# Mix-projection panels: new PSUM bank assignment and a reordered q/k panel schedule on the tensor and scalar engines

A Trainium2 kernel in raw Bass, reviewed for correctness before it was run.

## The reference

~~~python
import math
import jax, jax.numpy as jnp
from jax import lax
import numpy as np
D_MODEL = 1024
BATCH = 1
SEQ = 512
DEPTH = 1
POOL_WIDTH = D_MODEL // 2
POOL_WINDOWS = (2, 4, 8, 16)
N_POOL_GROUPS = len(POOL_WINDOWS)
POOL_GROUP = POOL_WIDTH // N_POOL_GROUPS
HEAD_DIM = 64
N_HEADS = (D_MODEL // 2) // HEAD_DIM
N_KV = 2
HEADS_PER_KV = N_HEADS // N_KV
Q_WIDTH = N_HEADS * HEAD_DIM
KV_WIDTH = N_KV * HEAD_DIM
CMP_STRIDE = 16
CMP_BLOCK = 2 * CMP_STRIDE
CMP_HIDDEN = 4 * HEAD_DIM
SLC_BLOCK = 64
N_SELECT = 16
WINDOW = 512
Q_BLOCK = SLC_BLOCK
ALIBI_MAX = 8.0
MIX_SIZES = (POOL_WIDTH, Q_WIDTH, KV_WIDTH, KV_WIDTH, KV_WIDTH, KV_WIDTH, KV_WIDTH, KV_WIDTH, 3 * N_HEADS, 2 * D_MODEL)
MIX_IN = sum(MIX_SIZES)
V_SLOTS = (3, 5, 7)
D_FF = 2816
ALPHA = (2.0 * DEPTH) ** 0.25
BETA = (8.0 * DEPTH) ** -0.25
LN_EPS = 1e-5
NEG = -1e30
FORCE = 1e9
kernel_name = 'hybrid_pool_nsa_macaron_block'
def layer_norm(x, g, b):
    xf = x.astype(jnp.float32)
    mu = jnp.mean(xf, axis=-1, keepdims=True)
    var = jnp.mean(jnp.square(xf - mu), axis=-1, keepdims=True)
    return ((xf - mu) * lax.rsqrt(var + LN_EPS) * g + b).astype(x.dtype)
def swiglu(h, w_in, w_out):
    gate, up = jnp.split(h @ w_in, 2, axis=-1)
    return (jax.nn.silu(gate) * up) @ w_out
def masked_softmax(s, mask):
    p = jax.nn.softmax(jnp.where(mask, s, NEG), axis=-1)
    return jnp.where(mask, p, 0.0)
def alibi_slopes(n_heads):
    return (2.0 ** (-ALIBI_MAX * np.arange(1, n_heads + 1) / n_heads)).astype(np.float32)
def cmp_to_slc_overlap(n_cmp, n_slc):
    start = np.arange(n_cmp)[:, None] * CMP_STRIDE
    blk = np.arange(n_slc)[None, :] * SLC_BLOCK
    return ((start < blk + SLC_BLOCK) & (start + CMP_BLOCK > blk)).astype(np.float32)
def pool_mixer(u, pool_w, pool_scale):
    b_, s_, p_ = u.shape
    uf = u.astype(jnp.float32)
    cs = jnp.concatenate([jnp.zeros((b_, 1, p_), jnp.float32), jnp.cumsum(uf, axis=1)], axis=1)
    t = jnp.arange(s_)
    means = []
    for gi, w in enumerate(POOL_WINDOWS):
        csg = cs[:, :, gi * POOL_GROUP:(gi + 1) * POOL_GROUP]
        lo = jnp.maximum(t + 1 - w, 0)
        cnt = (t + 1 - lo).astype(jnp.float32)
        means.append((csg[:, 1:] - csg[:, lo]) / cnt[None, :, None])
    pooled = jnp.stack(means, axis=2)
    delta = (pooled - uf.reshape(b_, s_, N_POOL_GROUPS, POOL_GROUP)).astype(u.dtype)
    mixed = jnp.einsum('bsgc,gcd->bsgd', delta, pool_w)
    return mixed.reshape(b_, s_, p_) * pool_scale
def compress(k, pos, w1, w2):
    b_, g_, s_, d_ = k.shape
    kc = k.reshape(b_, g_, s_ // CMP_STRIDE, CMP_STRIDE, d_)
    blocks = jnp.concatenate([kc[:, :, :-1], kc[:, :, 1:]], axis=3) + pos
    blocks = blocks.reshape(b_, g_, -1, CMP_BLOCK * d_)
    return jax.nn.gelu(blocks @ w1) @ w2
def nsa_attention(q, k_cmp, v_cmp, k_slc, v_slc, k_win, v_win, g_nsa,
                  cmp_pos_k, cmp_k_w1, cmp_k_w2, cmp_pos_v, cmp_v_w1, cmp_v_w2):
    b_, s_, _ = q.shape
    dt = q.dtype
    f32 = jnp.float32
    q = (q * HEAD_DIM ** -0.5).reshape(b_, s_, N_KV, HEADS_PER_KV, HEAD_DIM).transpose(0, 2, 3, 1, 4)
    to_kv = lambda a: a.reshape(b_, s_, N_KV, HEAD_DIM).transpose(0, 2, 1, 3)
    k_cmp, v_cmp, k_slc, v_slc, k_win, v_win = [to_kv(a) for a in (k_cmp, v_cmp, k_slc, v_slc, k_win, v_win)]
    gates = jax.nn.sigmoid(g_nsa).reshape(b_, s_, N_KV, HEADS_PER_KV, 3).transpose(0, 2, 3, 1, 4)
    kc = compress(k_cmp, cmp_pos_k, cmp_k_w1, cmp_k_w2)
    vc = compress(v_cmp, cmp_pos_v, cmp_v_w1, cmp_v_w2)
    n_cmp = kc.shape[2]
    n_slc = s_ // SLC_BLOCK
    n_sel = min(N_SELECT, n_slc)
    ks_blk = k_slc.reshape(b_, N_KV, n_slc, SLC_BLOCK, HEAD_DIM)
    vs_blk = v_slc.reshape(b_, N_KV, n_slc, SLC_BLOCK, HEAD_DIM)
    pad = ((0, 0), (0, 0), (WINDOW, 0), (0, 0))
    kw_pad = jnp.pad(k_win, pad)
    vw_pad = jnp.pad(v_win, pad)
    slopes = jnp.asarray(alibi_slopes(N_HEADS)).reshape(N_KV, HEADS_PER_KV)[None, :, :, None, None]
    cmp_end = jnp.arange(n_cmp) * CMP_STRIDE + CMP_BLOCK - 1
    overlap = jnp.asarray(cmp_to_slc_overlap(n_cmp, n_slc))
    bi = jnp.arange(b_)[:, None, None, None]
    gi = jnp.arange(N_KV)[None, :, None, None]
    blk_ids = jnp.arange(n_slc)
    in_blk = jnp.arange(SLC_BLOCK)
    win_off = jnp.arange(WINDOW + Q_BLOCK) - WINDOW
    m_sel = n_sel * SLC_BLOCK
    def query_block(qb):
        q0 = qb * Q_BLOCK
        t = q0 + jnp.arange(Q_BLOCK)
        qq = lax.dynamic_slice_in_dim(q, q0, Q_BLOCK, axis=3)
        dist = (t[:, None] - cmp_end[None, :]).astype(f32)
        s = jnp.einsum('bghqd,bgnd->bghqn', qq, kc, preferred_element_type=f32)
        p_cmp = masked_softmax(s - slopes * dist, dist >= 0)
        o_cmp = jnp.einsum('bghqn,bgnd->bghqd', p_cmp.astype(dt), vc)
        imp = jnp.einsum('bghqn,nj->bgqj', p_cmp, overlap)
        cur = t // SLC_BLOCK
        forced = (blk_ids[None, :] == 0) | (blk_ids[None, :] == cur[:, None]) | (blk_ids[None, :] == cur[:, None] - 1)
        future = blk_ids[None, :] > cur[:, None]
        score = jnp.where(future, NEG, jnp.where(forced, FORCE, imp))
        _, idx = lax.top_k(score, n_sel)
        k_sel = ks_blk[bi, gi, idx].reshape(b_, N_KV, Q_BLOCK, m_sel, HEAD_DIM)
        v_sel = vs_blk[bi, gi, idx].reshape(b_, N_KV, Q_BLOCK, m_sel, HEAD_DIM)
        pos = (idx[..., None] * SLC_BLOCK + in_blk).reshape(b_, N_KV, Q_BLOCK, m_sel)
        dist = (t[:, None] - pos).astype(f32)[:, :, None]
        s = jnp.einsum('bghqd,bgqmd->bghqm', qq, k_sel, preferred_element_type=f32)
        p = masked_softmax(s - slopes * dist, dist >= 0)
        o_slc = jnp.einsum('bghqm,bgqmd->bghqd', p.astype(dt), v_sel)
        kw = lax.dynamic_slice_in_dim(kw_pad, q0, WINDOW + Q_BLOCK, axis=2)
        vw = lax.dynamic_slice_in_dim(vw_pad, q0, WINDOW + Q_BLOCK, axis=2)
        sp = q0 + win_off
        dist = t[:, None] - sp[None, :]
        valid = (dist >= 0) & (dist < WINDOW) & (sp[None, :] >= 0)
        s = jnp.einsum('bghqd,bgkd->bghqk', qq, kw, preferred_element_type=f32)
        p = masked_softmax(s - slopes * dist.astype(f32), valid)
        o_win = jnp.einsum('bghqk,bgkd->bghqd', p.astype(dt), vw)
        g = lax.dynamic_slice_in_dim(gates, q0, Q_BLOCK, axis=3)
        return g[..., 0:1] * o_cmp + g[..., 1:2] * o_slc + g[..., 2:3] * o_win
    out = lax.map(query_block, jnp.arange(s_ // Q_BLOCK))
    return out.transpose(1, 0, 4, 2, 3, 5).reshape(b_, s_, Q_WIDTH)
def token_mixer(h, w_mix_in, pool_w, pool_scale, cmp_pos_k, cmp_k_w1, cmp_k_w2, cmp_pos_v, cmp_v_w1, cmp_v_w2,
                w_branch_a, w_branch_b, w_mix_out):
    z = h @ w_mix_in
    splits = np.cumsum(MIX_SIZES)[:-1].tolist()
    u_pool, q, k_cmp, v_cmp, k_slc, v_slc, k_win, v_win, g_nsa, g_br = jnp.split(z, splits, axis=-1)
    y_a = pool_mixer(u_pool, pool_w, pool_scale) @ w_branch_a
    y_b = nsa_attention(q, k_cmp, v_cmp, k_slc, v_slc, k_win, v_win, g_nsa,
                        cmp_pos_k, cmp_k_w1, cmp_k_w2, cmp_pos_v, cmp_v_w1, cmp_v_w2) @ w_branch_b
    g_a, g_b = jnp.split(jax.nn.sigmoid(g_br), 2, axis=-1)
    return (g_a * y_a + g_b * y_b) @ w_mix_out
def setup_inputs(seed: int = 0) -> dict:
    key = jax.random.key(seed)
    keys = jax.random.split(key, 40)
    cnt = [0]
    def nrm(shape, scale):
        k = keys[cnt[0]]
        cnt[0] += 1
        return jax.random.normal(k, shape, jnp.float32) * scale
    L, D = DEPTH, D_MODEL
    col_scale = np.concatenate([np.full((n,), BETA if i in V_SLOTS else 1.0) for i, n in enumerate(MIX_SIZES)])
    col_scale = jnp.asarray((col_scale * D ** -0.5).astype(np.float32))
    return {
        'x': nrm((BATCH, SEQ, D), 1.0),
        'c': nrm((BATCH, D), 1.0),
        'ln_in_g': 1.0 + nrm((D,), 0.02),
        'ln_in_b': nrm((D,), 0.02),
        'w_ada': nrm((L, D, 9 * D), D ** -0.5),
        'b_ada': nrm((L, 9 * D), 0.02),
        'ffn1_w_in': nrm((L, D, 2 * D_FF), D ** -0.5),
        'ffn1_w_out': nrm((L, D_FF, D), BETA * D_FF ** -0.5),
        'ln1_g': 1.0 + nrm((L, D), 0.02),
        'ln1_b': nrm((L, D), 0.02),
        'w_mix_in': nrm((L, D, MIX_IN), 1.0) * col_scale,
        'pool_w': nrm((L, N_POOL_GROUPS, POOL_GROUP, POOL_GROUP), POOL_GROUP ** -0.5),
        'pool_scale': 1.0 + nrm((L, POOL_WIDTH), 0.1),
        'cmp_pos_k': nrm((L, CMP_BLOCK, HEAD_DIM), 0.02),
        'cmp_k_w1': nrm((L, CMP_BLOCK * HEAD_DIM, CMP_HIDDEN), (CMP_BLOCK * HEAD_DIM) ** -0.5),
        'cmp_k_w2': nrm((L, CMP_HIDDEN, HEAD_DIM), CMP_HIDDEN ** -0.5),
        'cmp_pos_v': nrm((L, CMP_BLOCK, HEAD_DIM), 0.02),
        'cmp_v_w1': nrm((L, CMP_BLOCK * HEAD_DIM, CMP_HIDDEN), (CMP_BLOCK * HEAD_DIM) ** -0.5),
        'cmp_v_w2': nrm((L, CMP_HIDDEN, HEAD_DIM), CMP_HIDDEN ** -0.5),
        'w_branch_a': nrm((L, POOL_WIDTH, D), BETA * POOL_WIDTH ** -0.5),
        'w_branch_b': nrm((L, Q_WIDTH, D), BETA * Q_WIDTH ** -0.5),
        'w_mix_out': nrm((L, D, D), BETA * D ** -0.5),
        'ln2_g': 1.0 + nrm((L, D), 0.02),
        'ln2_b': nrm((L, D), 0.02),
        'ffn2_w_in': nrm((L, D, 2 * D_FF), D ** -0.5),
        'ffn2_w_out': nrm((L, D_FF, D), BETA * D_FF ** -0.5),
        'ln3_g': 1.0 + nrm((L, D), 0.02),
        'ln3_b': nrm((L, D), 0.02),
    }
def reference(x, c, ln_in_g, ln_in_b, w_ada, b_ada, ffn1_w_in, ffn1_w_out, ln1_g, ln1_b,
              w_mix_in, pool_w, pool_scale, cmp_pos_k, cmp_k_w1, cmp_k_w2, cmp_pos_v, cmp_v_w1, cmp_v_w2,
              w_branch_a, w_branch_b, w_mix_out, ln2_g, ln2_b, ffn2_w_in, ffn2_w_out, ln3_g, ln3_b):
    x = layer_norm(x, ln_in_g, ln_in_b)
    c_act = jax.nn.silu(c)
    for l in range(DEPTH):
        ada = (c_act @ w_ada[l] + b_ada[l]).reshape(c.shape[0], 3, 3, D_MODEL)
        mod = lambda i, j: ada[:, i, j][:, None, :]
        h = x * (1.0 + mod(0, 1)) + mod(0, 0)
        x = layer_norm(ALPHA * x + 0.5 * mod(0, 2) * swiglu(h, ffn1_w_in[l], ffn1_w_out[l]), ln1_g[l], ln1_b[l])
        h = x * (1.0 + mod(1, 1)) + mod(1, 0)
        y = token_mixer(h, w_mix_in[l], pool_w[l], pool_scale[l], cmp_pos_k[l], cmp_k_w1[l], cmp_k_w2[l],
                        cmp_pos_v[l], cmp_v_w1[l], cmp_v_w2[l], w_branch_a[l], w_branch_b[l], w_mix_out[l])
        x = layer_norm(ALPHA * x + mod(1, 2) * y, ln2_g[l], ln2_b[l])
        h = x * (1.0 + mod(2, 1)) + mod(2, 0)
        x = layer_norm(ALPHA * x + 0.5 * mod(2, 2) * swiglu(h, ffn2_w_in[l], ffn2_w_out[l]), ln3_g[l], ln3_b[l])
    return x
_drawn_inputs = setup_inputs
def setup_inputs(seed=0):
    import zlib
    import numpy as np
    out = dict(_drawn_inputs(seed))
    spreads = {}
    factors = {'ln_in_g': 2.737,
     'ln_in_b': 2.95,
     'b_ada': 4.96,
     'ln1_g': 2.98,
     'ln1_b': 2.849,
     'pool_scale': 5.365,
     'cmp_pos_k': 8.0,
     'cmp_k_w1': 8.0,
     'cmp_k_w2': 8.0,
     'cmp_pos_v': 22.978,
     'cmp_v_w1': 2.961,
     'cmp_v_w2': 2.676,
     'ln2_g': 2.809,
     'ln2_b': 2.878,
     'ln3_g': 7.892,
     'ln3_b': 8.716}
    for name, (base, spread) in spreads.items():
        noise = np.random.default_rng([zlib.crc32(name.encode()), seed]).standard_normal(out[name].shape)
        drawn = base * np.exp(spread * noise) if base else spread * noise
        out[name] = __import__('jax').numpy.asarray(drawn.astype(out[name].dtype))
    for name, factor in factors.items():
        out[name] = (out[name] * factor).astype(out[name].dtype)
    return out
~~~

## The kernel before

This version passed the check below.

Parts that the change does not touch are left out, as marked.

~~~python
import math
from contextlib import ExitStack
import numpy as np
import concourse.bass as bass
from concourse import mybir
F32 = mybir.dt.float32
F32R = mybir.dt.float32r
ALU = mybir.AluOpType
ACT = mybir.ActivationFunctionType
AX = mybir.AxisListType
P = 128
D = 1024
T = 512
KT = D // P
TT = T // P
F = 2816
FT = F // P
HEADS, HEAD = 8, 64
GROUPS = 2
HPG = HEADS // GROUPS
STRIDE = 16
N_CMP = T // STRIDE - 1
CPAD = 32
HID_T = 2
PAIRS = 16
WINDOWS = (2, 4, 8, 16)
NEG = -1e30
EPS = 1e-5
ALPHA = 2.0 ** 0.25
GELU_A, GELU_B = math.sqrt(2.0 / math.pi), 0.044715
OUT_SPLIT = (8, 7, 7)
IN_PANELS = 2 * FT
OUT_PANELS = 3 * KT
MIX = ["kc", "vc", "u0", "u1", "u2", "u3", "gate", "q0", "q1", "q2", "q3", "kslc", "kwin",
       "vslc", "vwin", "poolw"]
MIX8 = [n for n in MIX if n != "poolw"]
B_FFN1 = 0
B_MIX = B_FFN1 + IN_PANELS + OUT_PANELS
B_BRANCH = B_MIX + len(MIX)
B_MIXOUT = B_BRANCH + 3 * KT
B_FFN2 = B_MIXOUT + KT
N_PANELS = B_FFN2 + IN_PANELS + OUT_PANELS
assert B_MIX % 4 == 0 and B_FFN2 % 4 == 0
C_BADA, C_LNG, C_LNB, C_PSCALE, C_C = 0, 72, 104, 136, 140
N_COLS = 148
LNS = 4
P_OFF = [0, 128, 384, 768]
P_LEN = 1280
PAIR_UNITS = [(j, br) for j in range(HPG) for br in range(2)]
NPU = len(PAIR_UNITS)
TURNS = [(0, (0, 1)), (1, (0, 1)), (2, (0,)), (2, (1,)), (3, (0,)), (3, (1,))]
TURN_BANK = [4, 5, 7]
PT_T = 3 * P
PT_LEN = 13 * P
O_BANK = 6
FIRST = 6
FIRST_LOADS = [("p", 0), ("a", 0), ("a", 1), ("p", 1), ("a", 2), ("a", 3), ("p", 2), ("a", 4), ("a", 5), ("p", 3),
               ("a", 6), ("a", 7), ("p", 4), ("p", 5), ("p", 6)]
FIRST_SPLITS = [[1], [2], [3], [4], [], [5], [6], []]
AHEAD = 2
POOL_NORM = 5
LAST_ORDER = [0, 1, 5, 2, 3, 6, 4, 7]
SBUF_BASE = 16512
O_X = SBUF_BASE
O_HHI = O_X + 4 * KT * T
O_HLO = O_HHI + 4 * KT * T
O_RAW = O_HLO + 4 * KT * T
O_WHI = O_RAW + 2 * 4096
O_WLO = O_WHI + 4 * 4096
O_ADARAW = O_WLO + 4 * 4096
O_ACC = O_ADARAW + 3 * 2048
O_SCR = O_ACC + 3 * 4096
O_REGION = O_SCR + 4 * 2048
O_CONST = O_REGION + 2 * FT * 4 * T
def loads_of(p):
    return p // 2 + 1 + min(max((p - B_MIX) // 2 + 1, 0), FIRST // 2)
def need(eng, sem, value):
    if not isinstance(value, int) or value > 0:
        eng.wait_ge(sem, value)
def build(nc, xT, cols, ada_w, ada1, ffn_in, ffn_out, mix_w, pool_w, branch_w, mixout_w,
          w1, w2, pos, ident_in, dist_in, cbias_in, cmask_in, icnt_in, out):
    with ExitStack() as ctx:
        def at(name, shape, offset, dt=F32):
            return nc.alloc_sbuf_tensor_at(name, shape, dt, offset=offset)
        ctx.enter_context(nc.sbuf_tensor("whole", [P, 53200], F32))
        X = at("X", [P, KT, T], O_X)
# ... lines 87 to 99 left out
        R = O_REGION
# ... lines 101 to 104 left out
        first_b = at("first_b", [P, 8], R + 89600)
        qT = at("qT", [P, 4, T], R)
        kT = at("kT", [P, 2, T], R + 8192)
        V = at("V", [P, 2, TT, P], R + 12288)
        vT = at("vT", [P, 2, T], R + 16384)
        w1v = at("w1v", [P, PAIRS, 256], R)
        blocks = at("blocks", [P, 4 * 512 + 1], R + 20480)
        PT = at("PT", [P, 2, 2, PT_LEN], O_ADARAW)
# ... lines 113 to 121 left out
        G = at("G", [P, TT, 24], R + 55808)
# ... lines 123 to 137 left out
        VC = at("VC", [P, P], o + 1024)
# ... lines 139 to 142 left out
        posv = at("posv", [P, 2, PAIRS], o + 2688)
        w2s = at("w2s", [P, 2, HID_T, HEAD], o + 2816)
        icnt = at("icnt", [P, 4, 16], o + 3840)
        kcB = at("kcB", [P, 2 * N_CMP], o + 4096)
# ... lines 147 to 150 left out
        psum = ctx.enter_context(nc.psum_tensor("psum", [P, 8, T], F32))
        def bank(n, w=T):
            return psum[:, n, 0:w]
        def sem(name):
            return ctx.enter_context(nc.semaphore(name))
# ... lines 156 to 210 left out
        act_split = sem("act_split")
        kv_blocks = sem("kv_blocks")
        act_evac = sem("act_evac")
        pool_delta = sem("pool_delta")
        pool_hi_done = sem("pool_hi_done")
# ... lines 216 to 255 left out
        ADA_BASE = {1: 0, "mix": 48, 2: 96}
        N_ADA = {1: 6, "mix": 6, 2: 2}
        ADA_CHUNK = {1: 2, "mix": 5, 2: 8}
        ADA_SLOT = {1: [0, 0, 0], "mix": [16, 16, 16], 2: [32, 32, 32]}
        def ada_slot_count(phase, step, q):
            per = 2 if N_ADA[phase] == 6 else 1
            return ADA_SLOT[phase][q % 3] + per * step + q // 3 + 1
        def in_base(n):
            return B_FFN1 if n == 1 else B_FFN2
        def chunk_base(n):
            return 0 if n == 1 else FT
        @block.sync
        def _(sp):
# ... lines 269 to 277 left out
            def feed_forward(n):
# ... lines 279 to 297 left out
                with sp.Fori(0, 2) as it:
                    for m4 in range(4):
                        off = 0
                        for j, kn in enumerate(OUT_SPLIT):
                            i = 3 * m4 + j
                            panel(ob + 12 * it + i,
# ... lines 304 to 318 left out
            k8 = 0
            for i, name in enumerate(MIX):
                p = B_MIX + i
                if name == "poolw":
                    panel(p, pool_w[:, :], width=512, slot=p % 2)
                elif i < FIRST:
                    need(sp, split_done, p - 1)
                    at_ = 0
                    while at_ < KT:
                        k, m = divmod(KT * i + at_, FIRST)
                        n = min(FIRST - m, KT - at_)
                        sp.dma_start(raw[:, p % 2, at_ * P:(at_ + n) * P].rearrange("p (m c) -> p m c", c=P),
                                     mix_w[m:m + n, :, k * P:(k + 1) * P].rearrange("m p c -> p m c")).then_inc(
# ... lines 332 to 353 left out
            feed_forward(2)
            for i, m in enumerate(LAST_ORDER):
                sp.wait_ge(x_scaled, 8 * 3 + i + 1)
                sp.dma_start(out[m, :, :], X[:, m, :]).then_inc(out_stored, 16)
            sp.wait_ge(out_stored, 16 * KT)
        @block.gpsimd
        def _(gp):
# ... lines 361 to 367 left out
            def splits(start, end):
                head, tail = -(-start // 4), end // 4
                if head >= tail:
                    for p in range(start, end):
                        split(p, p % 4)
                    return
                for p in range(start, 4 * head):
                    split(p, p % 4)
# ... lines 376 to 395 left out
            for L, end in ((1, B_MIX), (2, B_FFN2)):
                if L == 1:
                    splits(0, end + 3)
                if L == 2:
                    splits(start, B_MIX + MIX.index("kwin") + 1)
                    gp.wait_ge(mixc_landed, 16 * 5)
                    alibi(0)
                    splits(B_MIX + MIX.index("kwin") + 1, B_BRANCH)
                    normalize(0)
                    alibi(1)
# ... lines 406 to 428 left out
        def _(pe):
            def product(o_, wslot, kk, xh, xl, first, last):
                ws = slice(kk * P, (kk + 1) * P)
                pe.matmul(o_, w_hi[:, wslot, ws], xh, start=first, stop=False)
                pe.matmul(o_, w_hi[:, wslot, ws], xl, start=False, stop=False)
                return pe.matmul(o_, w_lo[:, wslot, ws], xh, start=False, stop=last)
            def panel_over_h(p, wslot, b, h_wait=None):
                pe.wait_ge(split_done, p + 1)
                for k in range(KT):
# ... lines 438 to 440 left out
                ins.then_inc(panels_used, 1)
            def turn_modulation(s, b, taken):
                need(pe, ada_taken, taken)
                for m in range(8):
                    ins = pe.transpose(psum[:, b + m // 4, (m % 4) * P:(m % 4) * P + P],
# ... lines 446 to 489 left out
            def norm_stats(L):
                def columns(b, part, src):
                    for t in range(TT):
                        col = 4 * t + 2 * part
                        ins = pe.matmul(psum[:, b, col:col + 2], src[:, t * P:(t + 1) * P], inv[:, :],
                                        start=True, stop=True)
                    return ins
                pe.wait_ge(s_added, 6 * L)
                columns(2, 0, scr[:, 0, :])
# ... lines 499 to 510 left out
            def feed_forward(n):
                base, cb = in_base(n), chunk_base(n)
                def chunk(it, c2, b, taken=None):
                    c = 2 * it + c2
                    need(pe, hidden_made, cb + c - 1 if taken is None else taken)
                    for gu in range(2):
                        panel_over_h(base + 2 * c + gu, 2 * c2 + gu, b + gu)
                h0 = 0 if n == 1 else 16
                for i in range(FIRST * KT):
                    k, m = divmod(i, FIRST)
                    if m == 0:
                        if n == 1 and k + AHEAD < KT:
# ... lines 523 to 545 left out
                def out_tiles(it):
                    for m4 in range(4):
                        m = 4 * it + m4
                        if it == 0 and m4 < N_ADA[n] // 2:
                            turn_modulation(m4, 6, ada0 + m4)
                        if not isinstance(it, int) or m >= 2:
                            pe.wait_ge(z_done, zb + m - 1)
                        k = 0
                        for j, kn in enumerate(OUT_SPLIT):
                            i = 3 * m4 + j
                            pe.wait_ge(split_done, ob + 12 * it + i + 1)
                            if it == 0 and m4 == 0:
                                pe.wait_ge(act_split, cb + k + kn)
                            for kk in range(kn):
                                ins = product(bank(4 + m4 % 2), i % 4, kk, act_hi[:, k, :],
                                              act_lo[:, k, :], k == 0, k == FT - 1)
                                k += 1
                            ins.then_inc(panels_used, 1)
                out_tiles(0)
                out_tiles(1)
                pe.wait_ge(ada_taken, ada0 + N_ADA[n] // 2)
                norm_stats(1 if n == 1 else 3)
            pe.wait_ge(memset_done, 1)
            first_norm()
            first_norm_columns()
            first_modulation_rows(0)
            pe.wait_ge(ident_landed, 16)
            first_norm_row(0)
            first_norm_row(1)
            first_modulation_cols(0)
            first_modulation_rows(1)
            feed_forward(1)
            pidx = {name: B_MIX + i for i, name in enumerate(MIX)}
            def k8_panel(name):
                n = MIX8.index(name)
                if n < KT:
                    pe.wait_ge(kv_blocks, 4 * (n - FIRST + 1))
                else:
                    pe.wait_ge(act_evac, n - 3)
                p = pidx[name]
                panel_over_h(p, p % 4, n % 2)
            for i in range(FIRST * KT):
                k, m = divmod(i, FIRST)
                if m == 0:
                    pe.wait_ge(h_split, 8 + k + 1)
                if i % 8 == 0:
                    pe.wait_ge(split_done, B_MIX + i // 8 + 1)
                ins = product(bank(m), (B_MIX + i // 8) % 4, i % 8, h_hi[:, k, :], h_lo[:, k, :], k == 0, k == KT - 1)
                if i % 8 == 7:
                    ins.then_inc(panels_used, 1)
            k8_panel("gate")
            pe.wait_ge(mixc_landed, 16 * 5)
            pe.wait_ge(kv_blocks, 8)
            pe.wait_ge(act_evac, 1)
            for i in range(PAIRS):
                half = i // 8
                for kv in range(2):
                    first = 512 * (2 * kv + half) + 64 * (i % 8) + half
                    ins = pe.matmul(psum[64 * kv:64 * kv + 64, 2, 0:256], blocks[:, first:first + 64],
                                    (w1k, w1v)[kv][:, i, :], start=(i == 0), stop=(i == PAIRS - 1))
            ins.then_inc(cmp_hidden, 1)
            pe.wait_ge(act_evac, 4)
            for t in range(TT):
                ins = pe.transpose(psum[:, 4, P * t:P * t + P], vT[:, 0, t * P:(t + 1) * P], ident[:, :])
            ins.then_inc(gates_T, 1)
            k8_panel("q0")
            k8_panel("q1")
            pe.wait_ge(cmp_act, 1)
            for kt in range(HID_T):
                ins = pe.transpose(psum[:, 3, P * kt:P * kt + P], scr[:, 0, P * kt:P * kt + P], ident[:, :])
            ins.then_inc(cmp_turned, 1)
            k8_panel("q2")
            pe.wait_ge(const_landed, 16 * 3)
            pe.wait_ge(cmp_hidden_T, 1)
            for g in range(GROUPS):
                for kt in range(HID_T):
                    pe.matmul(psum[64 * g:64 * g + 64, 2, 0:N_CMP], w2s[:, 0, kt, :],
                              hidden[:, 2 * kt, 32 * g:32 * g + N_CMP], start=(kt == 0), stop=(kt == 1))
            for g in range(GROUPS):
                for kt in range(HID_T):
                    ins = pe.matmul(psum[0:31, 2, 64 + 64 * g:128 + 64 * g],
                                    hidden[:, 2 * kt + 1, 32 * g:32 * g + N_CMP], w2s[:, 1, kt, :],
                                    start=(kt == 0), stop=(kt == 1))
            ins.then_inc(cmp_kv, 1)
            k8_panel("q3")
            pe.wait_ge(cmp_kv_taken, 2)
            pe.wait_ge(act_evac, MIX8.index("q3") - 1)
            for t in range(TT):
                for j in range(HPG):
                    col = ((t % 2) * HPG + j) * 2 * N_CMP
                    ins = pe.matmul(psum[:, 6 + t // 2, col:col + 2 * N_CMP], qT[:, j, t * P:(t + 1) * P],
                                    kcB[:, :], start=True, stop=True)
                if t % 2:
                    ins.then_inc(cmp_scored, 1)
            k8_panel("kslc")
            k8_panel("kwin")
            def score(u, t):
                j, br = PAIR_UNITS[u]
                w = P * (t + 1)
                if u:
                    b = 2 * (t % 2)
                    pe.wait_ge(shifted, 2 * (4 * u + t - 1))
                    if u == 1 and t == 0:
                        pe.wait_ge(act_evac, MIX8.index("vwin") - 1)
                    if u == 1 and t == 1:
                        pe.wait_ge(v_taken, 2)
                else:
                    b = (2, 4, 6, 2)[t]
                    if t == 0:
                        pe.wait_ge(act_evac, MIX8.index("kwin") - 1)
                        pe.wait_ge(gates_taken, 1)
                        pe.wait_ge(cmp_kv_taken, 2)
                    if t == 2:
                        pe.wait_ge(cmp_shifted, 1)
                    if t == 3:
                        pe.wait_ge(shifted, 2)
                for hd in range(2):
                    rows = slice(64 * hd, 64 * hd + 64)
                    ins = pe.matmul(bank(b + hd, w), qT[rows, j, t * P:(t + 1) * P], kT[rows, br, 0:w],
                                    start=True, stop=True)
                ins.then_inc(scored, 1)
            for t in range(TT):
                score(0, t)
            k8_panel("vslc")
            k8_panel("vwin")
            pe.wait_ge(shifted, 8)
            for v in range(2):
                pe.wait_ge(act_evac, MIX8.index("vslc") - 1 + v)
                for t in range(TT):
                    ins = pe.transpose(psum[:, 2 + v, P * t:P * t + P], vT[:, v, t * P:(t + 1) * P], ident[:, :])
                ins.then_inc(v_turned, 1)
            p = pidx["poolw"]
            pe.wait_ge(split_done, p + 1)
            pe.wait_ge(pool_split, 4)
            for g in range(4):
                ins = product(bank(4 + g), p % 4, g, pool_hi[:, g, :], pool_lo[:, g, :], True, True)
                if g < 3:
                    ins.then_inc(pool_mixed, 1)
            ins.then_inc(panels_used, 1)
            pe.wait_ge(cmp_probs, 1)
            for g in range(GROUPS):
                pe.wait_ge(poolout_split, g + 1)
                for t in range(TT):
# ... lines 689 to 692 left out
            def turn(u, i):
# ... lines 694 to 698 left out
                if u == 0 and i < 2:
                    pe.wait_ge(cmp_PT_taken, i + 1)
                elif u == 0 and i == 2:
                    pe.wait_ge(poolout_split, 4)
                elif i in (0, 1, 5):
                    pe.wait_ge(turned_act, 3 * u + (-1, 0, 0, 0, 0, 1)[i])
                else:
# ... lines 706 to 713 left out
            def weigh(u):
                j, br = PAIR_UNITS[u]
                r = 32 * j
                halves = (slice(0, 64), slice(64, 128))
                if br == 0:
                    if j:
                        pe.wait_ge(o_split, j)
# ... lines 721 to 725 left out
                for kt in range(TT):
                    for hd in range(2):
                        if kt == 2:
                            pt = PT[:, u % 2, hd, 2 * PT_T:4 * PT_T].rearrange("p (t c) -> p t c", c=PT_T)[:, :, 2 * P:]
                        elif kt == 3:
                            pt = PT[:, u % 2, hd, 12 * P:].rearrange("p (t c) -> p t c", c=P)
                        else:
                            pt = PT[:, u % 2, hd, 4 * P * kt:4 * P * kt + PT_T * (TT - kt)]\
                                .rearrange("p (t c) -> p t c", c=PT_T)[:, :, 0:P]
                        ins = pe.matmul(psum[halves[hd], O_BANK, kt * P:T].rearrange("p (t c) -> p t c", c=P),
                                        V[:, br, kt, halves[hd]], pt,
                                        start=False, stop=(br == 1 and kt == TT - 1))
                ins.then_inc(o_made, 1)
            for s in range(1, NPU + 1):
# ... lines 740 to 753 left out
            for m in range(KT):
# ... lines 755 to 760 left out
                if m == 1:
                    pe.wait_ge(o_split, HPG)
                panel_over_h(p, p % 4, b)
                panel_over_h(p + 1, (p + 1) % 4, b + 1)
                p += 2
                if m == 0:
# ... lines 767 to 794 left out
        def _(act):
# ... lines 796 to 800 left out
            def split(p, slot, filled):
                act.wait_ge(raw_landed[slot % 2], 16 * filled)
                need(act, panels_used, p - 3)
                act.activation(w_hi[:, slot, :], raw[:, slot % 2, :], ACT.Copy).then_inc(split_hi, 1)
            todo = [0]
            def split_before(used):
# ... lines 807 to 818 left out
            def first_row(k):
                act.wait_ge(first_rows, k + 1)
                act.activation(arow[:, k, :], psum[:, 6 + k % 2, 0:2 * P],
                               ACT.Copy).then_inc(first_rows_taken, 1)
            def norm(L):
                act.wait_ge(var_done, L + 1)
# ... lines 825 to 827 left out
                if L == 3:
                    for i in range(2):
                        act.wait_ge(rows_ready, 2 * L + i + 1)
                        act.activation(scr[:, 2 + i, :], bank(6 + i), ACT.Copy).then_inc(rows_copied, 1)
                if L:
                    act.wait_ge(mod_ready, L + 1)
                if L < 3:
                    def make_h(m):
# ... lines 836 to 838 left out
                        act.activation(hbuf[:, m, :], X[:, m, :], ACT.Identity,
                                       bias=mod[:, 1, m:m + 1], scale=mod[:, 0, m:m + 1]).then_inc(h_made, 1)
                    def make_hi(m):
                        act.wait_ge(h_made, 7 * L + m)
                        act.activation(h_hi[:, m, :], hbuf[:, m, :], ACT.Copy).then_inc(h_hi_done, 1)
                    if L == 0:
                        act.wait_ge(scaled, 1)
                        act.activation(scr[:, 2, :], bank(2), ACT.Copy).then_inc(rows_copied, 1)
                        act.wait_ge(xhat_done, 1)
                        act.wait_ge(first_mod, 1)
                        act.activation(h_hi[:, 0, :], X[:, 0, :], ACT.Identity,
                                       bias=mod[:, 1, 0:1], scale=mod[:, 0, 0:1]).then_inc(h_hi_done, 1)
                        act.activation(scr[:, 3, :], bank(3), ACT.Copy).then_inc(rows_copied, 1)
                        first_row(1)
                        todo[0] = 1
                    else:
                        act.wait_ge(xhat_done, 8 * L + 1)
                        act.activation(h_hi[:, 0, :], X[:, 0, :], ACT.Identity,
                                       bias=mod[:, 1, 0:1], scale=mod[:, 0, 0:1]).then_inc(h_hi_done, 1)
                    for m in range(KT):
                        if L == 0:
# ... lines 860 to 867 left out
                        else:
                            if m == 1:
                                make_h(1)
                            elif 2 <= m + 1 < KT and m:
                                make_h(m + 1)
                            if m:
# ... lines 874 to 880 left out
                for m in range(KT) if L < 3 else LAST_ORDER:
# ... lines 882 to 885 left out
                    act.activation(X[:, m, :], X[:, m, :], ACT.Identity,
                                   bias=mod[:, 3, m:m + 1], scale=mod[:, 2, m:m + 1]).then_inc(x_scaled, 1)
            def feed_forward(n):
                base, cb = in_base(n), chunk_base(n)
                def chunk(it, c2, b=None):
                    c = 2 * it + c2
                    if not (isinstance(c, int) and c == 0):
                        act.wait_ge(hidden_made, cb + c)
                        act.activation(act_hi[:, c - 1, :] if isinstance(c, int) else
                                       act_hi[:, bass.ds(c - 1, 1), :].rearrange("p o t -> p (o t)"),
                                       scr[:, 1 - c2, :], ACT.Copy).then_inc(act_hi_done, 1)
                    if b is None:
                        split(base + 2 * c + 3, (2 * c2 + 3) % 4, loads_of(base) + c + 1)
                        act.wait_ge(panels_used, base + 2 * c + 1)
                    need(act, act_split, cb + c - 1)
                    act.activation(scr[:, c2, :], bank(2 * c2 if b is None else b), ACT.Tanh,
                                   scale=0.5).then_inc(tanh_done, 1)
                    if b is None:
                        split(base + 2 * c + 4, 2 * c2, loads_of(base) + c + 2)
                split_before(base + 5)
                act.wait_ge(panels_used, base + FIRST)
                for c in range(FIRST // 2):
                    chunk(c // 2, c % 2, 2 * c)
                    if c == 0:
# ... lines 910 to 912 left out
                act.wait_ge(panels_used, base + 7)
                chunk(1, 1, 6)
                split(p + 1, (p + 1) % 4, loads_of(p + 1))
                with act.Fori(2, FT // 2) as it:
                    chunk(it, 0)
                    chunk(it, 1)
                todo[0] = base + IN_PANELS + 3
                act.wait_ge(hidden_made, cb + FT)
                act.activation(act_hi[:, FT - 1, :], scr[:, (FT - 1) % 2, :], ACT.Copy).then_inc(act_hi_done, 1)
            act.dma_start(colv[:, :], cols[:, :]).then_inc(cols_landed, 16)
            act.dma_start(ident[:, :], ident_in[:, :]).then_inc(ident_landed, 16)
            act.wait_ge(cols_landed, 16)
            act.activation(cact[:, :], colv[:, C_C:C_C + 8], ACT.Tanh, scale=0.5).then_inc(c_tanh, 1)
            for m in range(0, KT, 2):
                act.wait_ge(x_landed[m // 2], 16)
                act.activation(hbuf[:, m, :], X[:, m, :], ACT.Square).then_inc(sq_done, 1)
            act.preload_act_table(ACT.Sqrt)
            split(0, 0, 1)
            norm(0)
            feed_forward(1)
            act.preload_act_table(ACT.Sqrt)
            for m in range(KT):
                split_before(B_FFN1 + IN_PANELS + 3 * m + 3)
                square(1, m)
            act.wait_ge(panels_used, B_MIX)
            act.dma_start(w1k[:, :, :], w1[0, :, :, :]).then_inc(mixc_landed, 16)
            act.dma_start(w1v[:, :, :], w1[1, :, :, :]).then_inc(mixc_landed, 16)
            act.dma_start(cbias[:, :, :, :], cbias_in[:, :, :, :]).then_inc(mixc_landed, 16)
            act.dma_start(cmask[:, :, :], cmask_in[:, :, :]).then_inc(mixc_landed, 16)
            act.dma_start(dist[:, :], dist_in[:, :]).then_inc(mixc_landed, 16)
            norm(1)
            def taken(name):
                return B_MIX + MIX.index(name) + 1
            def k8_bank(name):
                return MIX8.index(name) % 2
            def take_u(g):
                act.activation(pads[:, g % 2, 16:528], bank(2 + g), ACT.Copy).then_inc(act_evac, 1)
            def pool_high(g):
                act.wait_ge(pool_delta, g + 2)
                act.activation(pool_hi[:, g, :], pads[:, 2 + g % 2, 16:528], ACT.Copy).then_inc(pool_hi_done, 1)
            def take_q(j):
                wait_used(taken(f"q{j}"))
                act.activation(qT[:, j, :], bank(k8_bank(f"q{j}")), ACT.Copy, scale=HEAD ** -0.5).then_inc(act_evac, 1)
            wait_used(B_MIX + FIRST)
            act.wait_ge(pool_delta, 1)
            take_u(0)
            take_u(1)
            wait_used(taken("gate"))
            act.activation(vT[:, 0, :], bank(k8_bank("gate")), ACT.Tanh, scale=0.5).then_inc(act_evac, 1)
            act.wait_ge(pool_delta, 2)
            take_u(2)
            pool_high(0)
            act.wait_ge(pool_delta, 3)
            take_u(3)
            pool_high(1)
            take_q(0)
            pool_high(2)
            take_q(1)
            pool_high(3)
            act.wait_ge(cmp_hidden, 1)
            hb = psum[:, 2, 0:256]
            sq = scr[:, 1, 0:256]
            act.activation(sq, hb, ACT.Square).then_inc(cmp_sq, 1)
            act.wait_ge(cmp_arg, 1)
            act.activation(sq, sq, ACT.Tanh, scale=GELU_A).then_inc(cmp_tanh, 1)
            take_q(2)
            take_q(3)
            act.wait_ge(cmp_shifted, 1)
            act.activation(Pc[:, :, :, 0:N_CMP], Pc[:, :, :, 0:N_CMP], ACT.Exp).then_inc(cmp_exp, 1)
            for br, name in enumerate(("kslc", "kwin")):
                wait_used(taken(name))
                act.activation(kT[:, br, :], bank(k8_bank(name)), ACT.Copy).then_inc(act_evac, 1)
            def exps(u, t):
                for hd in range(2):
                    n = 8 * u + 2 * t + hd
                    act.wait_ge(shifted, n + 1)
                    pr = Pr[:, u % 2, hd, P_OFF[t]:P_OFF[t] + P * (t + 1)]
                    act.activation(pr, pr, ACT.Exp, bias=nmax[:, n:n + 1], scale=-1.0,
                                   accum_out=psumv[:, n:n + 1]).then_inc(exp_done, 1)
            def take_turned(u, i):
                if u >= 2:
                    act.wait_ge(o_made, u - 1)
                act.wait_ge(turned, 6 * u + i + 1)
                t, heads = TURNS[i]
                w = P * (t + 1)
                dst = PT[:, u % 2, heads[0]:heads[-1] + 1, PT_T * t:PT_T * t + w]
                src = bank(TURN_BANK[i % 3], w * len(heads)).rearrange("p (h c) -> p h c", c=w)
                act.activation(dst, src, ACT.Copy).then_inc(turned_act, 1)
            def take_heads(j):
                act.wait_ge(o_made, 2 * j + 2)
                act.activation(o_hi[:, j, :], bank(O_BANK), ACT.Copy).then_inc(o_hi_done, 1)
            for t in range(TT):
                exps(0, t)
            for v, name in enumerate(("vslc", "vwin")):
                wait_used(taken(name))
                act.activation(vT[:, v, :], bank(k8_bank(name)), ACT.Copy).then_inc(act_evac, 1)
            for g in range(4):
                act.wait_ge(pool_mixed, g + 1) if g < 3 else act.wait_ge(panels_used, taken("poolw"))
                act.activation(pool_hi[:, g, :], bank(4 + g), ACT.Copy,
                               scale=colv[:, C_PSCALE + g:C_PSCALE + g + 1]).then_inc(poolout_hi, 1)
            for s in range(1, NPU + 1):
                if s < NPU:
                    exps(s, 0)
                if s >= 3 and s % 2:
                    take_heads((s - 3) // 2)
                if s < NPU:
                    exps(s, 1)
                for i in range(2, 5):
                    take_turned(s - 1, i)
                if s < NPU:
                    exps(s, 2)
                if s in (4, 6):
                    split_before(B_BRANCH + s // 2 - 2)
                if s < NPU:
                    exps(s, 3)
            for m in range(KT):
                b = 4 * (m % 2)
                for q in range(2):
                    wait_used(B_BRANCH + 3 * m + q + 1)
                    if m >= 2 and q == 0:
                        act.wait_ge(br_split, m - 1)
                    act.activation(tab[:, m % 2, q, :], bank(b + q), ACT.Tanh, scale=0.5).then_inc(br_tanh, 1)
                if m == 0:
                    take_heads(HPG - 1)
                act.wait_ge(br_mixed, m + 1)
                act.activation(mixed_hi[:, m, :], tab[:, m % 2, 0, :], ACT.Copy).then_inc(br_hi, 1)
            act.preload_act_table(ACT.Sqrt)
            for m in range(KT):
                split_before(B_MIXOUT + m + 1)
# ... lines 1042 to 1050 left out
        def _(dve):
# ... lines 1052 to 1056 left out
            def sums(L, m):
                if m == 0 or m == KT - 1:
                    return
                if m > 1:
                    dve.wait_ge(s_added, 6 * (L - 1) + m - 1)
# ... lines 1062 to 1117 left out
            def center(L, m):
# ... lines 1119 to 1122 left out
                dve.tensor_tensor(X[:, m, :], X[:, m, :], scr[:, 2, :] if L == 3 else bank(6),
                                  ALU.subtract).then_inc(scaled, 1)
            def scale(L, m):
                if L == 3:
                    dve.wait_ge(rows_copied, 2 * 1 + 2)
# ... lines 1128 to 1132 left out
            def norm_tiles(L):
# ... lines 1134 to 1136 left out
                for m in range(tiles):
                    if 2 <= m and m + 1 < tiles:
                        center(L, m + 1)
                    scale(L, m)
                    if m == 1:
                        center(L, 2)
# ... lines 1143 to 1161 left out
            def feed_forward(n):
# ... lines 1163 to 1171 left out
                def chunk(it, c2, with_ada, b=None):
# ... lines 1173 to 1184 left out
                    dve.wait_ge(gated, cb + c + 1)
                    dve.wait_ge(panels_used, base + (FIRST if b is not None and b < FIRST else 2 * c + 2))
                    dve.tensor_tensor(scr[:, c2, :], scr[:, c2, :], bank(b0 + 1), ALU.mult).then_inc(hidden_made, 1)
                    if b is not None:
# ... lines 1189 to 1286 left out
            norm_tiles(1)
            def taken(name):
                return B_MIX + MIX.index(name) + 1
            dve.wait_ge(h_split, 16)
            for i in range(4):
# ... lines 1292 to 1295 left out
            dve.wait_ge(const_landed, 16 * 3)
            for kv, name in enumerate(("kc", "vc")):
                dve.wait_ge(panels_used, B_MIX + FIRST)
                for half in range(2):
                    for r in range(2):
                        for g in range(GROUPS):
# ... lines 1302 to 1307 left out
                            if r == 1:
                                ins.then_inc(kv_blocks, 1)
            for g, w in enumerate(WINDOWS):
                dve.wait_ge(act_evac, (1, 2, 4, 5)[g])
                u = pads[:, g % 2, :]
                s = pads[:, 2 + g % 2, :]
# ... lines 1314 to 1367 left out
            def over_blocks(v, t):
                return v[:, 8 * t:8 * t + 8].rearrange("p (h o) -> p h o", o=1).broadcast_to([P, 8, N_CMP])
            for t in range(TT):
                ins = dve.tensor_tensor(Pc[:, t, :, 0:N_CMP], Pc[:, t, :, 0:N_CMP], over_blocks(cst[:, 0, :], t), ALU.subtract)
# ... lines 1372 to 1385 left out
            def shift(u, t):
                j, br = PAIR_UNITS[u]
                w = P * (t + 1)
                dve.wait_ge(bias_made, 2 * j + 2)
# ... lines 1390 to 1398 left out
            def scales(u, part):
                j, br = PAIR_UNITS[u]
                ts = slice(0, 3) if part == 0 else slice(3, 4)
                cs = slice(8 * u + 2 * ts.start, 8 * u + 2 * ts.stop)
                dve.wait_ge(exp_done, cs.stop)
                link(dve.reciprocal(pscl[:, cs], psumv[:, cs]))
                c = 3 * j + 1 + br
                dve.tensor_tensor(pscl[:, cs].rearrange("p (t h) -> p t h", h=2),
                                  pscl[:, cs].rearrange("p (t h) -> p t h", h=2),
# ... lines 1408 to 1485 left out
def _tiles(w):
    K, N = w.shape
# ... lines 1488 to 1517 left out
def kernel(**inputs):
# ... lines 1519 to 1552 left out
    for name in arrays:
        arrays[name] = np.ascontiguousarray(arrays[name])
        ins[name] = nc.dram_tensor(f"in_{name}", arrays[name].shape, F32, kind="ExternalInput").ap()
    out = nc.dram_tensor("out_0", (KT, P, T), F32, kind="ExternalOutput").ap()
# ... lines 1557 to 1562 left out
~~~

## The change

The gate and q0 panels go into PSUM banks 6 and 7, which are idle at that point, so they no longer wait for the kc and vc banks to be drained. With that freedom each later panel moves one step earlier, so the tensor engine has a panel to run while the compression MLP waits on the other engines. A shared `MIX_BANK` table replaces the `n % 2` rule on both engines. The scalar engine drains kslc and kwin before the compressed-branch exponential, and the first score waits for kslc alone.

~~~diff
--- before.py
+++ after.py
@@ -33,8 +33,9 @@
 OUT_PANELS = 3 * KT
 MIX = ["kc", "vc", "u0", "u1", "u2", "u3", "gate", "q0", "q1", "q2", "q3", "kslc", "kwin",
        "vslc", "vwin", "poolw"]
 MIX8 = [n for n in MIX if n != "poolw"]
+MIX_BANK = {n: i if i < 8 else i % 2 for i, n in enumerate(MIX8)}
 B_FFN1 = 0
 B_MIX = B_FFN1 + IN_PANELS + OUT_PANELS
 B_BRANCH = B_MIX + len(MIX)
 B_MIXOUT = B_BRANCH + 3 * KT
@@ -577,14 +578,14 @@
             feed_forward(1)
             pidx = {name: B_MIX + i for i, name in enumerate(MIX)}
             def k8_panel(name):
                 n = MIX8.index(name)
-                if n < KT:
-                    pe.wait_ge(kv_blocks, 4 * (n - FIRST + 1))
-                else:
+                if name in ("q1", "q2"):
+                    pe.wait_ge(kv_blocks, 4 if name == "q1" else 8)
+                elif n > KT:
                     pe.wait_ge(act_evac, n - 3)
                 p = pidx[name]
-                panel_over_h(p, p % 4, n % 2)
+                panel_over_h(p, p % 4, MIX_BANK[name])
             for i in range(FIRST * KT):
                 k, m = divmod(i, FIRST)
                 if m == 0:
                     pe.wait_ge(h_split, 8 + k + 1)
@@ -593,8 +594,9 @@
                 ins = product(bank(m), (B_MIX + i // 8) % 4, i % 8, h_hi[:, k, :], h_lo[:, k, :], k == 0, k == KT - 1)
                 if i % 8 == 7:
                     ins.then_inc(panels_used, 1)
             k8_panel("gate")
+            k8_panel("q0")
             pe.wait_ge(mixc_landed, 16 * 5)
             pe.wait_ge(kv_blocks, 8)
             pe.wait_ge(act_evac, 1)
             for i in range(PAIRS):
@@ -607,15 +609,15 @@
             pe.wait_ge(act_evac, 4)
             for t in range(TT):
                 ins = pe.transpose(psum[:, 4, P * t:P * t + P], vT[:, 0, t * P:(t + 1) * P], ident[:, :])
             ins.then_inc(gates_T, 1)
-            k8_panel("q0")
             k8_panel("q1")
+            k8_panel("q2")
             pe.wait_ge(cmp_act, 1)
             for kt in range(HID_T):
                 ins = pe.transpose(psum[:, 3, P * kt:P * kt + P], scr[:, 0, P * kt:P * kt + P], ident[:, :])
             ins.then_inc(cmp_turned, 1)
-            k8_panel("q2")
+            k8_panel("q3")
             pe.wait_ge(const_landed, 16 * 3)
             pe.wait_ge(cmp_hidden_T, 1)
             for g in range(GROUPS):
                 for kt in range(HID_T):
@@ -626,9 +628,9 @@
                     ins = pe.matmul(psum[0:31, 2, 64 + 64 * g:128 + 64 * g],
                                     hidden[:, 2 * kt + 1, 32 * g:32 * g + N_CMP], w2s[:, 1, kt, :],
                                     start=(kt == 0), stop=(kt == 1))
             ins.then_inc(cmp_kv, 1)
-            k8_panel("q3")
+            k8_panel("kslc")
             pe.wait_ge(cmp_kv_taken, 2)
             pe.wait_ge(act_evac, MIX8.index("q3") - 1)
             for t in range(TT):
                 for j in range(HPG):
@@ -636,9 +638,8 @@
                     ins = pe.matmul(psum[:, 6 + t // 2, col:col + 2 * N_CMP], qT[:, j, t * P:(t + 1) * P],
                                     kcB[:, :], start=True, stop=True)
                 if t % 2:
                     ins.then_inc(cmp_scored, 1)
-            k8_panel("kslc")
             k8_panel("kwin")
             def score(u, t):
                 j, br = PAIR_UNITS[u]
                 w = P * (t + 1)
@@ -651,9 +652,9 @@
                         pe.wait_ge(v_taken, 2)
                 else:
                     b = (2, 4, 6, 2)[t]
                     if t == 0:
-                        pe.wait_ge(act_evac, MIX8.index("kwin") - 1)
+                        pe.wait_ge(act_evac, MIX8.index("kslc") - 1)
                         pe.wait_ge(gates_taken, 1)
                         pe.wait_ge(cmp_kv_taken, 2)
                     if t == 2:
                         pe.wait_ge(cmp_shifted, 1)
@@ -942,24 +943,22 @@
             act.dma_start(dist[:, :], dist_in[:, :]).then_inc(mixc_landed, 16)
             norm(1)
             def taken(name):
                 return B_MIX + MIX.index(name) + 1
-            def k8_bank(name):
-                return MIX8.index(name) % 2
             def take_u(g):
                 act.activation(pads[:, g % 2, 16:528], bank(2 + g), ACT.Copy).then_inc(act_evac, 1)
             def pool_high(g):
                 act.wait_ge(pool_delta, g + 2)
                 act.activation(pool_hi[:, g, :], pads[:, 2 + g % 2, 16:528], ACT.Copy).then_inc(pool_hi_done, 1)
             def take_q(j):
                 wait_used(taken(f"q{j}"))
-                act.activation(qT[:, j, :], bank(k8_bank(f"q{j}")), ACT.Copy, scale=HEAD ** -0.5).then_inc(act_evac, 1)
+                act.activation(qT[:, j, :], bank(MIX_BANK[f"q{j}"]), ACT.Copy, scale=HEAD ** -0.5).then_inc(act_evac, 1)
             wait_used(B_MIX + FIRST)
             act.wait_ge(pool_delta, 1)
             take_u(0)
             take_u(1)
             wait_used(taken("gate"))
-            act.activation(vT[:, 0, :], bank(k8_bank("gate")), ACT.Tanh, scale=0.5).then_inc(act_evac, 1)
+            act.activation(vT[:, 0, :], bank(MIX_BANK["gate"]), ACT.Tanh, scale=0.5).then_inc(act_evac, 1)
             act.wait_ge(pool_delta, 2)
             take_u(2)
             pool_high(0)
             act.wait_ge(pool_delta, 3)
@@ -976,13 +975,13 @@
             act.wait_ge(cmp_arg, 1)
             act.activation(sq, sq, ACT.Tanh, scale=GELU_A).then_inc(cmp_tanh, 1)
             take_q(2)
             take_q(3)
+            for br, name in enumerate(("kslc", "kwin")):
+                wait_used(taken(name))
+                act.activation(kT[:, br, :], bank(MIX_BANK[name]), ACT.Copy).then_inc(act_evac, 1)
             act.wait_ge(cmp_shifted, 1)
             act.activation(Pc[:, :, :, 0:N_CMP], Pc[:, :, :, 0:N_CMP], ACT.Exp).then_inc(cmp_exp, 1)
-            for br, name in enumerate(("kslc", "kwin")):
-                wait_used(taken(name))
-                act.activation(kT[:, br, :], bank(k8_bank(name)), ACT.Copy).then_inc(act_evac, 1)
             def exps(u, t):
                 for hd in range(2):
                     n = 8 * u + 2 * t + hd
                     act.wait_ge(shifted, n + 1)
@@ -1004,9 +1003,9 @@
             for t in range(TT):
                 exps(0, t)
             for v, name in enumerate(("vslc", "vwin")):
                 wait_used(taken(name))
-                act.activation(vT[:, v, :], bank(k8_bank(name)), ACT.Copy).then_inc(act_evac, 1)
+                act.activation(vT[:, v, :], bank(MIX_BANK[name]), ACT.Copy).then_inc(act_evac, 1)
             for g in range(4):
                 act.wait_ge(pool_mixed, g + 1) if g < 3 else act.wait_ge(panels_used, taken("poolw"))
                 act.activation(pool_hi[:, g, :], bank(4 + g), ACT.Copy,
                                scale=colv[:, C_PSCALE + g:C_PSCALE + g + 1]).then_inc(poolout_hi, 1)
~~~

## The check

The check is the build for the chip, then a run in the instruction-level simulator with its race detector on. The run must end, and the outputs must be finite and agree with the reference within bounds. The ways it can end:

A. it passes
B. a data race: two accesses to the same memory (SBUF, PSUM or DRAM) that nothing orders, a PSUM bank conflict among them
C. a semaphore race: a wait that different increments can meet, or an increment or clear that is not ordered with a wait and can change what the wait sees
D. deadlock or hang: instructions wait on each other for ever, whether the build finds the cycle, the simulator stops, or the run times out
E. NaN or inf turns up in an output or on the way
F. wrong values: finite, but they differ from the reference by more than the check allows
G. a read of memory that was never written or still holds another tile's data, or an access out of bounds
H. the build refuses the kernel: no space, an operand or instruction that the hardware rules do not allow, or a check of the builder such as low-precision accumulation
I. the chip stops the program with an error

## The review, before the run

**PSUM banks.** `MIX_BANK` gives gate 6, q0 7, q1 0, q2 1, q3 0, kslc 1, kwin 0, vslc 1, vwin 0.
- Banks 6 and 7 were last read in `norm_tiles(1)`, for example by `center` through `bank(6)`. Gate follows the FIRST loop, whose last wait is `h_split >= 16`. That needs every normalised tile, so those reads are over.
- q1 and q2 wait `kv_blocks` 4 and 8, which frees the kc and vc banks.
- The compressed scores reuse banks 6 and 7 after `act_evac >= 9`. Gate is 3 and q0 is 6, so both are drained.

**`act_evac` counts.** The order on ACT is u0 1, u1 2, gate 3, u2 4, u3 5, q0 6, q1 7, q2 8, q3 9, kslc 10, kwin 11, vslc 12, vwin 13.
- With `n - 3`, q3 waits 7 (q1), kslc 8 (q2), kwin 9 (q3), vslc 10 (kslc) and vwin 11 (kwin). Each value is the previous user of that bank.
- `score(0, 0)` now waits 10. Unit 0 has `br` 0 and reads only kslc. Unit 1 waits 13, which covers kwin.

**Progress.** Panels are still consumed in index order, so slots and `panels_used` keep their meaning. ACT now waits for kwin before `cmp_shifted`. PE issues kwin after the compressed scores and needs only `act_evac >= 9`, which ACT gives earlier. q3 needs q1, which ACT takes before it waits on `cmp_hidden`. No cycle was found.

**SBUF overlays.** This place deserves the least trust.
- `qT = at("qT", [P, 4, T], R)` and `w1v = at("w1v", [P, PAIRS, 256], R)` start at the same address.
- `w1v` takes 16 × 256 × 4 = 16384 bytes per partition. `qT[:, 0, :]` takes the first 2048, which are `w1v[:, 0:2, :]`.
- The compression loop on PE reads `(w1k, w1v)[kv][:, i, :]`. ACT's `take_q(0)` writes `qT[:, 0, :]`.

Before the change, `k8_panel("q0")` stood after the compression loop. `wait_used(taken("q0"))` therefore also meant that PE had finished reading `w1v`. That was the only visible order between the two.

Now `k8_panel("q0")` stands before `pe.wait_ge(mixc_landed, 16 * 5)` and before the loop. `panels_used` reaches `taken("q0")` with none of the 32 compression matmuls issued.

The remaining ACT gates before `take_q(0)` are `pool_delta` up to 3, through `take_u(3)` and `pool_high(1)`. DVE raises 2 and 3 from the pooling windows, which wait on `act_evac` 1 and 2. No visible line ties them to PE's compression. ACT waits on `cmp_hidden` only after `take_q(1)` and `pool_high(3)`.

So the write of `qT[:, 0, :]` and the reads of `w1v[:, 0, :]` and `w1v[:, 1, :]` are unordered. If ACT wins, part of the v compression uses q values as weights.

The DMA into `w1v` has the same gap. PE's wait on `mixc_landed` used to sit in front of q0's increment and now sits behind it. ACT issues that DMA but no visible ACT line waits for it before `take_q(0)`.

The other overlays hold. q1, q2 and q3 come after the loop on PE. `kT` at R + 8192 is written after `cmp_hidden`. `vT` at R + 16384 begins where `w1v` ends.

The one escape would be a hidden DVE wait on `gates_T` or `cmp_hidden` before the third `pool_delta`. `cmp_hidden` is unlikely there, since ACT consumes it only after all four pool groups. A `gates_T` wait amid the pool groups cannot be ruled out, but is improbable.

**Numerics and shapes.** Operands, scales and shapes are the same as before. The race detector should report the overlap even if the simulated timing leaves the values intact.

Chances: A 7%, B 86%, C 1%, D 2%, E 0.5%, F 2%, G 1%, H 0.4%, I 0.1%.

Forecast: B

## The result

The version failed with a data race.

~~~text
RaceCondition: Single-core race (core 0)
WRITE(qT_74) without proper synchronization with prior op READ(w1v_78) which is PE instruction #1934, but this WRITE is only synchronized with PE instructions through #1932.
Prior Instruction I-2564 :  PE Matmult out=[dt.float32@psum_set+263168:[[4096, 64], [1, 256]]] in=[dt.float32@w1v_78_set:[[4096, 128], [1, 256]], dt.float32@blocks_79_set+1024:[[2049, 128], [1, 64]]] start_tensor_calc=True stop_tensor_calc=False tile_size=(128, 64) tile_position=(0, 64) 
Current Instruction I-5611 : ACT Activation wait:S[panels_used]>=76 out=[dt.float32@qT_74_set:[[2048, 128], [1, 512]]] in=[dt.float32@psum_set+3584:[[4096, 128], [1, 512]], 0, 0.125, 0] func=ActivationFunctionType.Copy  update:S[act_evac]++1
~~~

## The repair

A later version passed the same check. Against the failing version:

~~~diff
--- before.py
+++ after.py
@@ -958,28 +958,28 @@
             take_u(1)
             wait_used(taken("gate"))
             act.activation(vT[:, 0, :], bank(MIX_BANK["gate"]), ACT.Tanh, scale=0.5).then_inc(act_evac, 1)
             act.wait_ge(pool_delta, 2)
             take_u(2)
             pool_high(0)
             act.wait_ge(pool_delta, 3)
             take_u(3)
             pool_high(1)
+            pool_high(2)
+            act.wait_ge(cmp_hidden, 1)
             take_q(0)
-            pool_high(2)
-            take_q(1)
             pool_high(3)
-            act.wait_ge(cmp_hidden, 1)
             hb = psum[:, 2, 0:256]
             sq = scr[:, 1, 0:256]
             act.activation(sq, hb, ACT.Square).then_inc(cmp_sq, 1)
             act.wait_ge(cmp_arg, 1)
             act.activation(sq, sq, ACT.Tanh, scale=GELU_A).then_inc(cmp_tanh, 1)
+            take_q(1)
             take_q(2)
             take_q(3)
             for br, name in enumerate(("kslc", "kwin")):
                 wait_used(taken(name))
                 act.activation(kT[:, br, :], bank(MIX_BANK[name]), ACT.Copy).then_inc(act_evac, 1)
             act.wait_ge(cmp_shifted, 1)
             act.activation(Pc[:, :, :, 0:N_CMP], Pc[:, :, :, 0:N_CMP], ACT.Exp).then_inc(cmp_exp, 1)
             def exps(u, t):
                 for hd in range(2):
~~~

## Which parts matter

Each of these was run through the same check:

- only the part of the repair at lines 967 to 971 (from `take_q(0)`) of the failing version: read memory that it had not written, or went out of bounds ("RuntimeError: Attempt to read data for sbuf tensor qT_74 (id: 32) accessed memory that's potentially conflicting with /   - w1v_78 (line 85, ")
- only the part of the repair at lines 977 to 977 (from `take_q(2)`) of the failing version: failed with a data race, as before

## Why

**The fault.** Two tensors share an address:

- `qT = at("qT", [P, 4, T], R)`
- `w1v = at("w1v", [P, PAIRS, 256], R)`

One slice `qT[:, 0, :]` is 512 × 4 = 2048 bytes per partition. One slice of `w1v` is 256 × 4 = 1024 bytes. So writing `qT[:, 0, :]` overwrites `w1v[:, 0, :]` and `w1v[:, 1, :]`.

ACT writes that slice in `take_q(0)`, behind `wait_used(taken("q0"))`. `B_MIX` is 44 + 24 = 68 and q0 has index 7 in `MIX`, so the wait is for 76. This is the message's `S[panels_used]>=76`. Its source, `psum_set+3584`, is 7 × 512: bank 7, q0's new bank.

Before the change, `k8_panel("q0")` followed the compression loop on PE. `panels_used` could reach 76 only after every read of `w1v`. The overlay depended on that order, with no wait of its own. The change put `k8_panel("q0")` in front of the loop. The same count now says nothing about `w1v`.

**The tool's pair.** The prior matmul reads `blocks` at +1024 and writes PSUM at 263168 = 64 × 4096 + 1024, which is partition 64, bank 2. In the loop, `first` is 512 × (2·1 + 0) + 0 + 0 = 1024 only for kv = 1, i = 0, and `start_tensor_calc=True` agrees. It is the first read of `w1v`.

ACT is ordered through PE #1932 and the read is #1934. This fits #1932 as the last matmul of q0 and #1933 as the `w1k` matmul of i = 0.

Nothing else in ACT's path closes the gap. Its visible gates before `take_q(0)` are `panels_used` counts of panels that PE runs before the loop and `pool_delta` values, and its wait on `cmp_hidden` came only after `take_q(1)` and `pool_high(3)`.

**The repair.** The line that cures it is `act.wait_ge(cmp_hidden, 1)` placed before `take_q(0)`. `cmp_hidden` is incremented by the last compression matmul. The Trainium skill's page "TensorE: Matmul & The Clock Gate" says matmuls complete in program order, so the wait covers all reads of `w1v`. It also covers the load of `w1v`, since PE passed `mixc_landed` before the loop. This is a real order, not a silenced check.

The runs of parts agree:

- Adding only `take_q(1)` before `take_q(2)` leaves `take_q(0)` ahead of the wait, and the race remains.
- The other part alone moves the wait but deletes `take_q(1)` without putting it back. The tool then stops on a read of `qT` bytes that still belong to `w1v`. By the code this is `qT[:, 1, :]`, read by the compressed scores and never written. The race is no longer what fails first.

The added `take_q(1)` therefore only restores the deleted call. Moving that call is not needed for the race, since q1's panel already followed the loop on PE. Advancing `pool_high(2)` is not needed by the code shown either. Both look like scheduling, so that ACT does other work before it waits. The `act_evac` order is unchanged.

A smaller repair would be to move only `act.wait_ge(cmp_hidden, 1)` to just before `take_q(0)` and leave the rest. No cycle is visible in this: the compression loop itself waits on `mixc_landed`, `kv_blocks` 8 and `act_evac` 1, and the version that passed also has ACT in this wait with `take_q(0)` still to come. Not run.

The bank table, the new PE waits and the earlier drains of kslc and kwin stay in the version that passed.

**Not settled.** It is not shown whether the load of `w1v` also raced with `take_q(0)`, or whether the simulated timing would have spoiled any value.

## On a chip

It could do harm. The Trainium skill's page "Trainium Architecture — The Big Picture" says engines run independently and that unsynchronised access to the same memory is a real hazard, and no semaphore here holds ACT's write back until PE has read `w1v`. If ACT's write landed first, the value compression would use q values as weights for pairs 0 and 1 and give finite wrong results; which engine wins on a chip was not run.

## The review in hindsight

The review was right. The deciding step was to look past the PSUM banks, which the change was about, to SBUF addresses: "`qT = at("qT", [P, 4, T], R)` and `w1v = at("w1v", [P, PAIRS, 256], R)` start at the same address." It then asked what had ordered the two before, and found that "`wait_used(taken("q0"))` therefore also meant that PE had finished reading `w1v`."

It weighed the alternatives by listing ACT's remaining gates before `take_q(0)` and noting that the wait on `cmp_hidden` came too late. It left open a hidden DVE wait on `gates_T`, which the tool's message rules out. The tool's message has exactly this pair, with slice 0 of `w1v` and the write of `qT`.

Its statement that q1, q2 and q3 are safe because they "come after the loop on PE" agrees with the version before the change, which passed with `take_q(0)` and `take_q(1)` ahead of the wait on `cmp_hidden` and both panels after the loop. The repair does not test it, since it puts every `take_q` after the wait. The possible second race with the load of `w1v` follows from the code shown, but no run reported it.

## What to carry to other kernels

When a change moves work earlier in one engine's stream, list every wait elsewhere that counts that work, and ask what else the count used to imply. A semaphore on a producer may also be the only thing that orders the reuse of an overlaid buffer. Check the raw addresses of everything the consumer writes, not only the banks the change is about. When a call is moved, make sure the removal and the insertion go in together: here half of the move led to a read of bytes that still belonged to the old tensor.
